# Attention stage: delay the low-part value product by one step and re-time the semaphores around pt_hi and pt_lo

A Trainium2 kernel in raw Bass, reviewed for correctness before it was run.

## The reference

~~~python
import math
import jax, jax.numpy as jnp
from jax import lax
import numpy as np
D_MODEL = 1024
BATCH = 1
SEQ = 2048
DEPTH = 1
N_META = 16
MLA_HEADS = 4
QK_NOPE_DIM = 128
QK_ROPE_DIM = 64
QK_HEAD_DIM = QK_NOPE_DIM + QK_ROPE_DIM
V_HEAD_DIM = 128
Q_LORA_RANK = 256
KV_LORA_RANK = 256
ROPE_THETA = 10000.0
Q_BLOCK = 128
DN_HEADS = 4
DN_HEAD_DIM = 128
DN_WIDTH = DN_HEADS * DN_HEAD_DIM
DN_CONV_WIDTH = 4
DN_CHUNK = 64
MIX_WIDTH = MLA_HEADS * V_HEAD_DIM + DN_WIDTH
IN_COLS = Q_LORA_RANK + KV_LORA_RANK + QK_ROPE_DIM + 3 * DN_WIDTH + DN_WIDTH + 2 * DN_HEADS
D_FF = 2816
FFN_CONV_WIDTH = 3
NORM_EPS = 1e-6
kernel_name = "hymba_mla_gdn_convglu_layer"
def _rmsnorm(x, w):
    xf = x.astype(jnp.float32)
    y = xf * lax.rsqrt(jnp.mean(xf * xf, axis=-1, keepdims=True) + NORM_EPS)
    return (y * w.astype(jnp.float32)).astype(x.dtype)
def _l2norm(x):
    return x * lax.rsqrt(jnp.sum(x * x, axis=-1, keepdims=True) + NORM_EPS)
def _causal_dwconv(x, w):
    width, channels = w.shape
    return lax.conv_general_dilated(
        x, w[:, None, :].astype(x.dtype), window_strides=(1,),
        padding=[(width - 1, 0)], dimension_numbers=("NWC", "WIO", "NWC"),
        feature_group_count=channels)
def _rope(x, pos):
    half = x.shape[-1] // 2
    inv_freq = ROPE_THETA ** (-jnp.arange(half, dtype=jnp.float32) / half)
    ang = pos.astype(jnp.float32)[:, None] * inv_freq[None, :]
    cos = jnp.cos(ang)[None, :, None, :]
    sin = jnp.sin(ang)[None, :, None, :]
    xf = x.astype(jnp.float32)
    x1, x2 = xf[..., :half], xf[..., half:]
    return jnp.concatenate([x1 * cos - x2 * sin, x1 * sin + x2 * cos], axis=-1).astype(x.dtype)
def _causal_attention(q, k, v):
    B, H, L, dq = q.shape
    dv = v.shape[-1]
    nb = -(-L // Q_BLOCK)
    Lp = nb * Q_BLOCK
    pad = ((0, 0), (0, 0), (0, Lp - L), (0, 0))
    q, k, v = jnp.pad(q, pad), jnp.pad(k, pad), jnp.pad(v, pad)
    scale = 1.0 / math.sqrt(dq)
    q_blocks = q.reshape(B, H, nb, Q_BLOCK, dq).transpose(2, 0, 1, 3, 4)
    key_pos = jnp.arange(Lp)
    def one_block(args):
        qb, start = args
        s = jnp.einsum("bhqd,bhkd->bhqk", qb, k).astype(jnp.float32) * scale
        q_pos = start + jnp.arange(Q_BLOCK)
        mask = key_pos[None, :] <= q_pos[:, None]
        p = jax.nn.softmax(jnp.where(mask, s, -jnp.inf), axis=-1)
        return jnp.einsum("bhqk,bhkd->bhqd", p.astype(v.dtype), v)
    out = lax.map(one_block, (q_blocks, jnp.arange(nb) * Q_BLOCK))
    return out.transpose(1, 2, 0, 3, 4).reshape(B, H, Lp, dv)[:, :, :L]
def _mla(q_lat, kv_lat, k_pe, pos, q_a_norm_w, w_q_b, kv_a_norm_w, w_kv_b,
         q_norm_w, k_norm_w, mla_out_norm_w):
    B, L, _ = q_lat.shape
    q = (_rmsnorm(q_lat, q_a_norm_w) @ w_q_b).reshape(B, L, MLA_HEADS, QK_HEAD_DIM)
    kv = (_rmsnorm(kv_lat, kv_a_norm_w) @ w_kv_b).reshape(B, L, MLA_HEADS, QK_NOPE_DIM + V_HEAD_DIM)
    k_nope, v = kv[..., :QK_NOPE_DIM], kv[..., QK_NOPE_DIM:]
    k = jnp.concatenate(
        [k_nope, jnp.broadcast_to(k_pe[:, :, None, :], (B, L, MLA_HEADS, QK_ROPE_DIM))], axis=-1)
    q = _rmsnorm(q, q_norm_w)
    k = _rmsnorm(k, k_norm_w)
    q = jnp.concatenate([q[..., :QK_NOPE_DIM], _rope(q[..., QK_NOPE_DIM:], pos)], axis=-1)
    k = jnp.concatenate([k[..., :QK_NOPE_DIM], _rope(k[..., QK_NOPE_DIM:], pos)], axis=-1)
    o = _causal_attention(q.transpose(0, 2, 1, 3), k.transpose(0, 2, 1, 3), v.transpose(0, 2, 1, 3))
    o = _rmsnorm(o.transpose(0, 2, 1, 3), mla_out_norm_w)
    return o.reshape(B, L, MLA_HEADS * V_HEAD_DIM)
def _chunk_gated_delta_rule(q, k, v, g, beta):
    B, H, T, dk = q.shape
    dv = v.shape[-1]
    C = DN_CHUNK
    N = T // C
    q = q * (1.0 / math.sqrt(dk))
    q = q.reshape(B, H, N, C, dk)
    k = k.reshape(B, H, N, C, dk)
    v = v.reshape(B, H, N, C, dv)
    g = jnp.cumsum(g.reshape(B, H, N, C), axis=-1)
    beta = beta.reshape(B, H, N, C)
    tri = jnp.tril(jnp.ones((C, C), dtype=bool))
    strict = jnp.tril(jnp.ones((C, C), dtype=jnp.float32), -1)
    decay = jnp.exp(jnp.where(tri, g[..., :, None] - g[..., None, :], -jnp.inf))
    k_beta = k * beta[..., None]
    v_beta = v * beta[..., None]
    a_strict = jnp.einsum("bhnid,bhnjd->bhnij", k_beta, k) * decay * strict
    eye = jnp.eye(C, dtype=jnp.float32)
    t_inv = lax.linalg.triangular_solve(
        eye + a_strict, jnp.broadcast_to(eye, a_strict.shape),
        left_side=True, lower=True, unit_diagonal=True)
    u = jnp.einsum("bhnij,bhnjd->bhnid", t_inv, v_beta)
    w = jnp.einsum("bhnij,bhnjd->bhnid", t_inv, k_beta * jnp.exp(g)[..., None])
    qk = jnp.einsum("bhnid,bhnjd->bhnij", q, k) * decay
    def step(S, inp):
        q_c, k_c, u_c, w_c, g_c, qk_c = inp
        v_new = u_c - jnp.einsum("bhcd,bhde->bhce", w_c, S)
        o = (jnp.einsum("bhcd,bhde->bhce", q_c * jnp.exp(g_c)[..., None], S)
             + jnp.einsum("bhij,bhje->bhie", qk_c, v_new))
        g_last = g_c[..., -1]
        S = (S * jnp.exp(g_last)[..., None, None]
             + jnp.einsum("bhcd,bhce->bhde", k_c * jnp.exp(g_last[..., None] - g_c)[..., None], v_new))
        return S, o
    to_scan = lambda t: jnp.moveaxis(t, 2, 0)
    S0 = jnp.zeros((B, H, dk, dv), jnp.float32)
    _, o = lax.scan(step, S0, (to_scan(q), to_scan(k), to_scan(u), to_scan(w), to_scan(g), to_scan(qk)))
    return jnp.moveaxis(o, 0, 2).reshape(B, H, T, dv)
def _gated_deltanet(qkv, z, a, b, dn_conv_w, dn_A_log, dn_dt_bias, dn_out_norm_w):
    B, L, _ = qkv.shape
    qkv = jax.nn.silu(_causal_dwconv(qkv, dn_conv_w)).astype(jnp.float32)
    heads = lambda t: t.reshape(B, L, DN_HEADS, DN_HEAD_DIM).transpose(0, 2, 1, 3)
    q = _l2norm(heads(qkv[..., :DN_WIDTH]))
    k = _l2norm(heads(qkv[..., DN_WIDTH:2 * DN_WIDTH]))
    v = heads(qkv[..., 2 * DN_WIDTH:])
    beta = jax.nn.sigmoid(b.astype(jnp.float32)).transpose(0, 2, 1)
    g = (-jnp.exp(dn_A_log.astype(jnp.float32))
         * jax.nn.softplus(a.astype(jnp.float32) + dn_dt_bias.astype(jnp.float32))).transpose(0, 2, 1)
    pad = (-N_META) % DN_CHUNK
    p4 = ((0, 0), (0, 0), (pad, 0), (0, 0))
    p3 = ((0, 0), (0, 0), (pad, 0))
    o = _chunk_gated_delta_rule(jnp.pad(q, p4), jnp.pad(k, p4), jnp.pad(v, p4),
                                jnp.pad(g, p3), jnp.pad(beta, p3))[:, :, pad:]
    o = _rmsnorm(o.transpose(0, 2, 1, 3), dn_out_norm_w)
    o = o * jax.nn.silu(z.reshape(B, L, DN_HEADS, DN_HEAD_DIM).astype(jnp.float32))
    return o.reshape(B, L, DN_WIDTH).astype(qkv.dtype if False else z.dtype)
def _conv_glu(h, w_gate, w_up, ffn_conv_w, ffn_conv_b, w_down):
    gate = _causal_dwconv(h @ w_gate, ffn_conv_w) + ffn_conv_b
    return (jax.nn.silu(gate) * (h @ w_up)) @ w_down
def setup_inputs(seed: int = 0) -> dict:
    key = jax.random.key(seed)
    ks = jax.random.split(key, 26)
    f32 = jnp.float32
    nrm = lambda k, shape, scale: jax.random.normal(k, shape, f32) * scale
    gain = lambda k, shape: 1.0 + 0.02 * jax.random.normal(k, shape, f32)
    Ld = DEPTH
    dt = jnp.exp(jax.random.uniform(ks[14], (Ld, DN_HEADS), f32, math.log(1e-3), math.log(1e-1)))
    return {
        "x": nrm(ks[0], (BATCH, SEQ, D_MODEL), 1.0),
        "meta_tokens": nrm(ks[1], (N_META, D_MODEL), 1.0),
        "attn_norm_w": gain(ks[2], (Ld, D_MODEL)),
        "w_in": nrm(ks[3], (Ld, D_MODEL, IN_COLS), D_MODEL ** -0.5),
        "q_a_norm_w": gain(ks[4], (Ld, Q_LORA_RANK)),
        "w_q_b": nrm(ks[5], (Ld, Q_LORA_RANK, MLA_HEADS * QK_HEAD_DIM), Q_LORA_RANK ** -0.5),
        "kv_a_norm_w": gain(ks[6], (Ld, KV_LORA_RANK)),
        "w_kv_b": nrm(ks[7], (Ld, KV_LORA_RANK, MLA_HEADS * (QK_NOPE_DIM + V_HEAD_DIM)), KV_LORA_RANK ** -0.5),
        "q_norm_w": gain(ks[8], (Ld, QK_HEAD_DIM)),
        "k_norm_w": gain(ks[9], (Ld, QK_HEAD_DIM)),
        "mla_out_norm_w": gain(ks[10], (Ld, V_HEAD_DIM)),
        "dn_conv_w": nrm(ks[11], (Ld, DN_CONV_WIDTH, 3 * DN_WIDTH), DN_CONV_WIDTH ** -0.5),
        "dn_A_log": jnp.log(jax.random.uniform(ks[12], (Ld, DN_HEADS), f32, 1.0, 16.0)),
        "dn_dt_bias": dt + jnp.log(-jnp.expm1(-dt)),
        "dn_out_norm_w": gain(ks[13], (Ld, DN_HEAD_DIM)),
        "w_out": nrm(ks[15], (Ld, MIX_WIDTH, D_MODEL), MIX_WIDTH ** -0.5),
        "ffn_norm_w": gain(ks[16], (Ld, D_MODEL)),
        "w_gate": nrm(ks[17], (Ld, D_MODEL, D_FF), D_MODEL ** -0.5),
        "w_up": nrm(ks[18], (Ld, D_MODEL, D_FF), D_MODEL ** -0.5),
        "ffn_conv_w": nrm(ks[19], (Ld, FFN_CONV_WIDTH, D_FF), FFN_CONV_WIDTH ** -0.5),
        "ffn_conv_b": nrm(ks[20], (Ld, D_FF), 0.01),
        "w_down": nrm(ks[21], (Ld, D_FF, D_MODEL), D_FF ** -0.5),
    }
def reference(x, meta_tokens, attn_norm_w, w_in, q_a_norm_w, w_q_b, kv_a_norm_w, w_kv_b,
              q_norm_w, k_norm_w, mla_out_norm_w, dn_conv_w, dn_A_log, dn_dt_bias,
              dn_out_norm_w, w_out, ffn_norm_w, w_gate, w_up, ffn_conv_w, ffn_conv_b, w_down):
    B = x.shape[0]
    meta = jnp.broadcast_to(meta_tokens[None].astype(x.dtype), (B, N_META, D_MODEL))
    h = jnp.concatenate([meta, x], axis=1)
    L = h.shape[1]
    pos = jnp.arange(L, dtype=jnp.int32)
    c1 = Q_LORA_RANK
    c2 = c1 + KV_LORA_RANK
    c3 = c2 + QK_ROPE_DIM
    c4 = c3 + 3 * DN_WIDTH
    c5 = c4 + DN_WIDTH
    c6 = c5 + DN_HEADS
    for l in range(DEPTH):
        u = _rmsnorm(h, attn_norm_w[l])
        proj = u @ w_in[l]
        q_lat, kv_lat, k_pe = proj[..., :c1], proj[..., c1:c2], proj[..., c2:c3]
        dn_qkv, dn_z = proj[..., c3:c4], proj[..., c4:c5]
        dn_a, dn_b = proj[..., c5:c6], proj[..., c6:]
        y_mla = _mla(q_lat, kv_lat, k_pe, pos, q_a_norm_w[l], w_q_b[l], kv_a_norm_w[l], w_kv_b[l],
                     q_norm_w[l], k_norm_w[l], mla_out_norm_w[l])
        y_dn = _gated_deltanet(dn_qkv, dn_z, dn_a, dn_b, dn_conv_w[l], dn_A_log[l], dn_dt_bias[l],
                               dn_out_norm_w[l])
        mixed = jnp.concatenate([y_mla, y_dn], axis=-1)
        h = h + mixed @ w_out[l]
        h = h + _conv_glu(_rmsnorm(h, ffn_norm_w[l]), w_gate[l], w_up[l], ffn_conv_w[l],
                          ffn_conv_b[l], w_down[l])
    return h[:, N_META:]
_drawn_inputs = setup_inputs
def setup_inputs(seed=0):
    import zlib
    import numpy as np
    out = dict(_drawn_inputs(seed))
    spreads = {}
    factors = {'q_a_norm_w': 4.972,
     'kv_a_norm_w': 2.909,
     'q_norm_w': 4.541,
     'k_norm_w': 4.69,
     'mla_out_norm_w': 11.256,
     'dn_out_norm_w': 21.721,
     'ffn_norm_w': 4.694,
     'ffn_conv_b': 27.318}
    for name, (base, spread) in spreads.items():
        noise = np.random.default_rng([zlib.crc32(name.encode()), seed]).standard_normal(out[name].shape)
        drawn = base * np.exp(spread * noise) if base else spread * noise
        out[name] = __import__('jax').numpy.asarray(drawn.astype(out[name].dtype))
    for name, factor in factors.items():
        out[name] = (out[name] * factor).astype(out[name].dtype)
    return out
~~~

## The kernel before

This version passed the check below.

Parts that the change does not touch are left out, as marked.

~~~python
import collections
from contextlib import ExitStack
import numpy as np
import concourse.bass as bass
from concourse import mybir
F32 = mybir.dt.float32
F32R = mybir.dt.float32r
ALU = mybir.AluOpType
ACT = mybir.ActivationFunctionType
AX = mybir.AxisListType
P = 128
SEQ = 2048
N_META = 16
L = N_META + SEQ
TILES = -(-L // P)
LP = TILES * P
D = 1024
KD = D // P
HEADS = 4
NOPE, ROPE, VD = 128, 64, 128
QK = NOPE + ROPE
HALF = ROPE // 2
LORA = 256
DNW = 512
CHUNK = 64
DN_PAD = (-N_META) % CHUNK
CHUNKS = (DN_PAD + L) // CHUNK
C_KPE = 2 * LORA
C_QKV = C_KPE + ROPE
C_Z = C_QKV + 3 * DNW
C_AB = C_Z + DNW
TOKW = 2 * LORA + DNW + ROPE + 2 * HEADS
D_FF = 2816
FT = D_FF // P
EPS = 1e-6
OUT_EARLY, OUT_SPLIT = 4, 3
REST_ROW, M_SKIP = 40, 32
OUT_STEPS = ("eps_set", "z_exp", "z_one", "squared", "summed", "log", "rooted", "gated", "yg_ready", "mixed", "turned", "m_half",
             "m_ready")
QW, KVW = HEADS * QK, HEADS * (NOPE + VD)
# ... lines 41 to 79 left out
class Room:
    def __init__(self, nc, ctx, stage, side="left"):
        self.nc, self.ctx, self.stage, self.side, self.made = nc, ctx, stage, side, []
    def sb(self, name, shape, dt=F32):
        return self.ctx.enter_context(self.nc.sbuf_tensor(f"{self.stage}_{name}", shape, dt, side=self.side))
    def ps(self, name, shape, dt=F32):
        return self.ctx.enter_context(self.nc.psum_tensor(f"{self.stage}_{name}", shape, dt))
    def sem(self, name):
        self.made.append(self.nc.alloc_semaphore(f"{self.stage}_{name}"))
# ... lines 89 to 101 left out
def stage_project(nc, A, S):
    with ExitStack() as ctx:
        r = Room(nc, ctx, "pj")
        PIECE = 368
        COLUMNS = ((0, 0, PIECE), (1, PIECE, PIECE), (2, 2 * PIECE, TOKW - 2 * PIECE))
# ... lines 107 to 123 left out
        LAT_TILE = TILES - 4
# ... lines 125 to 384 left out
def stage_qkv(nc, A, S):
    with ExitStack() as ctx:
        r = Room(nc, ctx, "qkv")
        KPE_RING = 6
# ... lines 389 to 438 left out
        W_PARTS = (slice(0, QW), slice(QW, QW + KVW))
# ... lines 440 to 724 left out
def gates(nc, ctx, A, S, bank, ident, id_made):
    r = Room(nc, ctx, "gt")
    W = NC * 2
# ... lines 728 to 812 left out
    def vectors(dve):
        n = [0]
        def step(ins, wait=True):
            n[0] += 1
            ins.then_inc(chain_v, 1)
# ... lines 818 to 851 left out
    def products(pe):
# ... lines 853 to 857 left out
        pe.matmul(pB[:, 0:W], only[0], gf, start=True, stop=True)
        pe.matmul(pB[:, W:2 * W], only[1], gf, start=True, stop=True).then_inc(sums, 1)
    def turn(pe):
        pe.wait_ge(chain_a, 5)
# ... lines 862 to 905 left out
def stage_conv(nc, A, S):
    with ExitStack() as ctx:
        r = Room(nc, ctx, "cv")
        MT, TAPS = CV_MT, CV_TAPS
        NG, CG = 2, 3
        N = L // (NG * CG)
        YW = DT * P
        TURNED = 2 * DNW // P
# ... lines 914 to 922 left out
        LAST_PARTS = ((0, 0, CG), (1, 0, CG - 1), (1, CG - 1, CG))
        FIRST_ROWS = N * CG // P * P
# ... lines 925 to 935 left out
        QUADS = [(q, list(b)) for q, b in enumerate(np.array_split(np.arange(DT), -(-DT // 4)))]
        NQ = len(QUADS)
        ACT_QUADS, DVE_QUADS = (NQ + 1) // 2, NQ // 2
# ... lines 939 to 941 left out
        LAST_PLACE = 2 * HEADS - 1
# ... lines 943 to 1132 left out
        def _(pe):
# ... lines 1134 to 1136 left out
            PASSES = ((w_hi, u_hi), (w_lo, u_hi), (w_hi, u_lo))
            LAST_TURN = (NG - 1, len(PASSES) - 1)
            FIRST_ORDER = {(0, 2): (1, 0), (1, 0): (1, 1), (1, 1): (0, 2)}
            def multiply(*turn_of):
                def run(t, s, u, late=False):
                    g, n_pass = FIRST_ORDER.get(turn_of, turn_of) if t == 0 else turn_of
                    if (t == 0 and turn_of == LAST_TURN) != late:
# ... lines 1144 to 1206 left out
AT_QB = 4
AT_GW = AT_QB * P
AT_GROUPS = SEQ // AT_GW
AT_ORDER = [(h, g) for h in range(HEADS) for g in range(AT_GROUPS)]
def at_key_part(g):
    return slice(N_META + AT_GW * g if g else 0, N_META + AT_GW * (g + 1))
CV_MT, CV_TAPS = 3 * DNW // P, 4
def cv_column(t):
    return (t + DNW // P) % CV_MT
BIG = 1e30
LEVELS = 6
DT = -(-CHUNKS // 2)
UNITS = 4
NC = 2 * DT
GLB, NGC, ED, BETA = range(4)
KINDS = 4
C2 = P // 2
HALVES = (slice(0, C2), slice(C2, P))
Q_LOG = -0.5 * float(np.log(P))
def stage_delta(nc, A, S):
    with ExitStack() as ctx:
        r = Room(nc, ctx, "dn")
        UH = UNITS * C2
        STEPS = LEVELS - 1
        LOADS = 3
        LATER_ROWS = L // 2 // P
        QUARTERS = ((0, 0), (1, 1), (0, 1), (1, 0))
# ... lines 1234 to 1257 left out
        ATTS = 3
# ... lines 1259 to 1405 left out
        def _(act):
# ... lines 1407 to 1437 left out
            def turned(t, s, u):
                act.wait_ge(bt_done[s], u + 1)
                act.wait_ge(x1_ready[1 - s], u + s)
                act.wait_ge(nt_ready[1 - s], STEPS * (u + s))
                act.activation(nn[:, 1, :, :], pB[:, 0:UH].rearrange("p (u n) -> p u n", n=C2), ACT.Copy).then_inc(bt_out[s], 1)
            def level(lv):
                def run(t, s, u):
                    for c in range(2):
                        act.wait_ge(p_done[c], STEPS * t + lv)
                        act.activation(pr[:, 2 * c:2 * c + 2, :], pP[c], ACT.Copy).then_inc(p_out[c], 1)
                return run
# ... lines 1449 to 1467 left out
        def _(dve):
# ... lines 1469 to 1486 left out
            def level(lv):
                def run(t, s, u):
                    for c in range(2):
                        dve.wait_ge(q_done[c], STEPS * t + lv)
                        if lv == 1:
                            dve.wait_ge(x1_ready[s], u + 1)
# ... lines 1493 to 1524 left out
        def _(pe):
# ... lines 1526 to 1554 left out
            def first(lv):
                def run(t, s, u):
                    if lv == 1:
                        pe.wait_ge(x0_ready[s], u + 1)
                    pe.wait_ge(nt_ready[s], STEPS * u + lv)
                    for c in range(2):
                        pe.wait_ge(x_step[c], STEPS * t + lv - 1)
                        if STEPS * t + lv > 1:
                            pe.wait_ge(p_out[c], STEPS * t + lv - 1)
                        for un in (2 * c, 2 * c + 1):
                            for rows in HALVES:
# ... lines 1566 to 1569 left out
            def second(lv):
                def run(t, s, u):
                    if lv == 1:
                        pe.wait_ge(x1_ready[s], u + 1)
                    for c in range(2):
                        pe.wait_ge(p_out[c], STEPS * t + lv)
                        for un in (2 * c, 2 * c + 1):
                            if lv < STEPS:
# ... lines 1578 to 1583 left out
            def final(t, s, u):
                pe.wait_ge(scaled[s], u + 1)
                pe.wait_ge(s_ready[1], t)
                for un in range(UNITS):
                    if un % 2 == 0:
                        pe.wait_ge(x_step[un // 2], STEPS * (t + 1))
                    for hh, half in QUARTERS:
                        rows, to = HALVES[hh], HALVES[half]
# ... lines 1592 to 1595 left out
                for un in range(UNITS):
                    for rows in HALVES:
                        m = pe.matmul(pU[rows, un, :], xx[s][rows, un, 1, :], vb[s][rows, un, :], start=True, stop=True)
                m.then_inc(u_done[s], 1)
            def predict(c):
                def run(t, s, u):
# ... lines 1602 to 1608 left out
                    for gg in range(2):
                        for hh, rows in enumerate(HALVES):
                            m = pe.matmul(pV[rows, gg, :], wt[s][:, hh, 2 * c + gg, :], st[c][:, 2 * gg + hh, :],
                                          start=True, stop=True)
                    m.then_inc(ws[c], 1)
                    if c == 0:
# ... lines 1615 to 1618 left out
                    for gg in range(2):
                        for hh, rows in enumerate(HALVES):
                            m = pe.matmul(pO[c][rows, gg, :], qt[s][:, 2 * c + gg, hh, :], st[c][:, 2 * gg + hh, :], start=(gg == 0),
                                          stop=False, skip_group_check=True)
                    m.then_inc(qs[c], 1)
                return run
            def update(c):
                def run(t, s, u):
                    pe.wait_ge(v_ready[c], t + 1)
                    pe.wait_ge(s_ready[1 - c], t + c)
                    for gg in range(2):
                        for hh, half in QUARTERS:
                            rows, to = HALVES[hh], HALVES[half]
                            m = pe.matmul(pS[hh][to, gg, :], kd[s][rows, 2 * c + gg, to], vn[c][rows, gg, :], start=True, stop=True)
                    m.then_inc(ks[c], 1)
                return run
            def outputs(c):
                def run(t, s, u):
                    if c == 0:
                        pe.wait_ge(qk_ready[s], u + 1)
                    for gg in range(2):
                        for hh, rows in enumerate(HALVES):
                            m = pe.matmul(pO[c][rows, gg, :], qk[t % ATTS][rows, 2 * c + gg, :], vn[c][rows, gg, :], start=False, stop=True,
                                          skip_group_check=True)
                    m.then_inc(o_done[c], 1)
                return run
# ... lines 1645 to 1647 left out
def stage_attention(nc, A, S):
    with ExitStack() as ctx:
        r = Room(nc, ctx, "at")
        QB, GW, GROUPS, ORDER, key_part = AT_QB, AT_GW, AT_GROUPS, AT_ORDER, at_key_part
        NG = len(ORDER)
        STEPS = [QB * (g + 1) + 1 for _, g in ORDER]
        SCALE = float(QK) ** -0.5
        NPS, NPT, NPX = 3, 3, 3
        WIDEST = [max(N_META + P * (QB * g + i + 1) for _, g in ORDER[x::2] for i in range(QB)) for x in range(2)]
        def cut(i):
# ... lines 1658 to 1661 left out
            for k in range(n):
                end = at + P * (base + (k >= n - extra)) + (N_META if k == 0 else 0)
                out.append((i % QB, k, at, end, k == n - 1))
                at = end
            return out
        PIECES = [[x for i in range(QB * g, QB * g + QB) for x in cut(i)] for g in range(GROUPS)]
        PB = [sum(len(PIECES[g]) for _, g in ORDER[:n]) for n in range(NG + 1)]
        SB = [sum(STEPS[:n]) for n in range(NG + 1)]
        SLACK = [3] + [4] * (GROUPS - 1)
        def issued(n, m):
            if n + 1 == NG:
                return []
            count, room = len(PIECES[ORDER[n + 1][1]]), STEPS[n] - SLACK[ORDER[n][1]]
            return [k for k in range(count) if k * room // count == m]
        def finished(n, m):
            return [PIECES[ORDER[n + 1][1]][k][0] for k in issued(n, m) if PIECES[ORDER[n + 1][1]][k][4]]
        def turns(n, m):
            out = []
            if m == 0:
                out = [(n, 1), (n, 2)]
            elif m + 2 < STEPS[n]:
                out = ([(n - 1, None)] if m == 1 and n else []) + [(n, m + 2)]
            if m == STEPS[n] - 1 and n + 1 < NG:
                out.append((n + 1, 0))
            return out
        TURN = {x: i for i, x in enumerate([(0, 0)] + [x for n in range(NG) for m in range(STEPS[n]) for x in turns(n, m)]
                                           + [(NG - 1, None)])}
        SPLITS = [("k", 0), ("kr", 0), ("k", 1), ("kr", 1), ("v", 0), ("k", 2), ("kr", 2), ("v", 1),
                  ("k", 3), ("kr", 3), ("v", 2), ("v", 3)]
        NS = len(SPLITS)
        EARLY = 5
        SPLIT_AT = {}
# ... lines 1694 to 1698 left out
        def split_count(h, what, g):
            return NS * h + SPLITS.index((what, g)) + 1
        def first_tile(m):
            return max(m - 1, 0)
        k_hi = [S["wo_m"][0], r.sb("k_hi1", [P, L], F32R)]
# ... lines 1704 to 1707 left out
        vm_raw = S["at_vm_raw"]
        vm = r.sb("vm", [P, HEADS, 2, VD], F32R)
        qkm, qkm_rope = S["at_qkm"], S["at_qkm_rope"]
        sm = [r.sb(f"sm{i}", [N_META, HEADS, N_META]) for i in range(4)]
        sm_stat = r.sb("sm_stat", [N_META, 3, HEADS])
        sm_turned = r.sb("sm_turned", [N_META, HEADS, N_META])
        om = r.sb("om", [N_META, HEADS, VD])
        q_hi = [r.sb(f"q_hi{i}", [P, GW], F32R) for i in range(2)]
        q_lo, qr_lo = S["at_q_lo"], S["at_qr_lo"]
        qr_hi = [r.sb(f"qr_hi{i}", [P, GW], F32R) for i in range(2)]
        rows = [[r.sb(f"row{i}_{j}", [P, WIDEST[i] - P * (QB - 1 - j)]) for j in range(QB)] for i in range(2)]
        pt_hi = [r.sb(f"pt_hi{i}", [P, GW], F32R) for i in range(NPX)]
        pt_lo = [r.sb(f"pt_lo{i}", [P, GW], F32R) for i in range(NPX)]
        most = [r.sb(f"most{i}", [P, QB, 8]) for i in range(2)]
        stat = [r.sb(f"stat{i}", [P, 3, QB]) for i in range(2)]
        oT = [r.sb(f"oT{i}", [P, GW]) for i in range(2)]
        o_sb = [r.sb("o_sb0", [P, QB, VD]), S["wo_o_sb"]]
        ident = S["ident"]
        mask = r.sb("mask", [P, P])
# ... lines 1727 to 1730 left out
        NST = 3 * 2 * HEADS
        out_st, eps = S["at_rest"][:, 0:NST].rearrange("p (x h) -> p x h", x=3), S["at_rest"][:, NST:NST + 1]
        step = S["wo_step"]
        LAST_HEAD = GROUPS * (HEADS - 1)
        pS = [r.ps(f"pS{i}", [P, 512]) for i in range(NPS)]
        pT = [r.ps(f"pT{i}", [P, QB, P]) for i in range(NPT)]
        pO = [r.ps(f"pO{i}", [P, GW]) for i in range(2)]
        id_made, mask_made, m_loaded = S["id_made"], r.sem("mask_made"), S["at_m_loaded"]
        vm_clear = r.sem("vm_clear")
# ... lines 1740 to 1743 left out
        qk_done, s_out, max_step, maxed, p_ready = (r.sem(x) for x in ("qk_done", "s_out", "max_step", "maxed", "p_ready"))
        t_done, hi_done, t_used, pv_done = (r.sem(x) for x in ("t_done", "hi_done", "t_used", "pv_done"))
        o_copied, inverted, o_done, m_stored = (r.sem(x) for x in ("o_copied", "inverted", "o_done", "m_stored"))
        stored = [r.sem("stored0"), S["wo_stored"]]
        block = ctx.enter_context(nc.Block())
        @block.sync
        def _(sp):
            def load_q(n):
                h, g = ORDER[n]
                s = n % 2
                cols = slice(N_META + GW * g, N_META + GW * (g + 1))
                if n >= 2:
                    sp.wait_ge(qk_done, PB[n - 1])
# ... lines 1757 to 1759 left out
            def load_part(h, what, g):
# ... lines 1761 to 1763 left out
                if what == "v":
                    if h >= 2:
                        sp.wait_ge(pv_done, SB[GROUPS * (h - 1)])
                    at = N_META + GW * g
                    sp.dma_start(f(v[s][:, QB * g:QB * g + QB, 1, :]),
                                 S["v"][h, at:at + GW, :].rearrange("(j p) d -> p j d", p=P)).then_inc(loaded[what][g], 16)
                elif what == "k":
                    if h >= 2:
# ... lines 1772 to 1793 left out
            for half, of in ((1, S["o_dn"][DN_PAD + P:DN_PAD + 2 * P, :]), (0, S["o_mla"][P:2 * P, :])):
                sp.dma_start(S["wo_y1"][:, half * HEADS:(half + 1) * HEADS, :], of.rearrange("t (h d) -> t h d", d=P)).then_inc(
                    S["wo_y_loaded"][1], 16)
            h, g = ORDER[NG - 1]
            at = N_META + GW * g
            sp.wait_ge(o_done, NG)
            sp.dma_start(S["o_mla"][at:at + GW, h * VD:h * VD + VD].rearrange("(i p) d -> p i d", p=P),
                         o_sb[(NG - 1) % 2][:, :, :]).then_inc(S["wo_stored_last"], 16)
        @block.gpsimd
        def _(pool):
            pool.memset(f(vm[:, :, :, :]), 0.0).then_inc(vm_clear, 1)
            pool.memset(mask[:, :], 0.0).then_inc(mask_made, 1)
            pool.wait_ge(mask_made, 1)
# ... lines 1807 to 1828 left out
            pool.dma_start(S["o_mla"][0:N_META, :].rearrange("t (h d) -> t h d", d=VD), om[:, :, :]).then_inc(m_stored, 16)
            for n, (h, g) in enumerate(ORDER):
                at = N_META + GW * g
                if n == NG - 1:
                    break
                pool.wait_ge(o_done, n + 1)
                pool.dma_start(S["o_mla"][at:at + GW, h * VD:h * VD + VD].rearrange("(i p) d -> p i d", p=P),
                               o_sb[n % 2][:, :, :]).then_inc(stored[n % 2], 16)
                if n == 4:
# ... lines 1838 to 1848 left out
        def _(act):
# ... lines 1850 to 1858 left out
            def split(h, x):
                (what, g), s = SPLITS[x], h % 2
                cols, js = key_part(g), slice(QB * g, QB * g + QB)
                act.wait_ge(loaded[what][g], (32 if what == "kr" else 16) * (h + 1))
                if what == "v":
                    if h >= 2:
                        act.wait_ge(pv_done, SB[GROUPS * (h - 1)])
                    o = act.activation(v[s][:, js, 0, :], f(v[s][:, js, 1, :]), ACT.Copy)
                elif what == "k":
# ... lines 1868 to 1875 left out
            def exp(n, i):
                g = ORDER[n][1]
                w = N_META + P * (QB * g + i + 1)
                act.wait_ge(maxed, QB * n + i + 1)
                row, st = rows[n % 2][i], stat[n % 2]
                act.activation(row[:, 0:w], row[:, 0:w], ACT.Exp, bias=st[:, 0, i:i + 1],
                               accum_out=st[:, 1, i:i + 1]).then_inc(p_ready, 1)
            def hi(n, m):
                x, at = SB[n] + m, P * first_tile(m - QB * ORDER[n][1])
                act.wait_ge(t_done, TURN[n, m] + 1)
                if x >= NPX:
                    act.wait_ge(pv_done, x - NPX + 1)
                act.activation(pt_hi[x % NPX][:, at:GW], pT[TURN[n, m] % NPT][:, :, :].rearrange("p i n -> p (i n)")[:, at:GW],
                               ACT.Copy).then_inc(hi_done, 1)
            def outputs(n):
                act.wait_ge(pv_done, SB[n + 1])
                if n >= 2:
                    act.wait_ge(t_done, TURN[n - 2, None] + 1)
                act.activation(oT[n % 2][:, :], pO[n % 2][:, :], ACT.Copy).then_inc(o_copied, 1)
            def first_weights(k):
                act.wait_ge(S["wo_loaded"][k], 16)
                act.wait_ge(qk_done, PB[LAST_HEAD])
                act.wait_ge(pv_done, SB[LAST_HEAD])
                act.activation(first_w[k][0], S["wo_raw"][:, k, :], ACT.Copy).then_inc(S["wo_w_half"], 1)
            def first_gate(i):
# ... lines 1901 to 1920 left out
            FIRST = {(13, 8): lambda: first_weights(0), (14, 2): lambda: first_weights(1), (14, 3): lambda: first_weights(2),
# ... lines 1922 to 1927 left out
            act.wait_ge(vm_clear, 1)
            act.activation(vm[0:N_META, :, 0, :], vm_raw[:, :, :], ACT.Copy).then_inc(vm_half, 1)
            act.wait_ge(meta_dve, 3)
            act.activation(sm[2][:, :, :], sm[1][:, :, :], ACT.Exp).then_inc(meta_act, 1)
            for x in range(2, EARLY):
                split(0, x)
            act.wait_ge(meta_pe, 2)
            act.activation(sm_turned[:, :, :], pO[1][0:N_META, 0:HEADS * N_META].rearrange("p (h n) -> p h n", h=HEADS),
                           ACT.Copy).then_inc(meta_act, 1)
            for i in range(QB):
                exp(0, i)
            act.wait_ge(meta_pe, 3)
            act.activation(om[:, :, :], pO[0][0:N_META, :].rearrange("p (h d) -> p h d", h=HEADS), ACT.Copy).then_inc(meta_act, 1)
            split_q(1)
            hi(0, 0)
            for n in range(NG):
                for m in range(STEPS[n]):
                    if m == 0 and n:
                        outputs(n - 1)
# ... lines 1947 to 1960 left out
        def _(dve):
# ... lines 1962 to 1969 left out
            def split(h, x):
                (what, g), s = SPLITS[x], h % 2
                cols, js = key_part(g), slice(QB * g, QB * g + QB)
                dve.wait_ge(kv_half, NS * h + x + 1)
                if what == "v":
                    o = dve.tensor_tensor(v[s][:, js, 1, :], f(v[s][:, js, 1, :]), f(v[s][:, js, 0, :]), ALU.subtract)
                elif what == "k":
                    o = dve.tensor_tensor(k_lo[s][:, cols], f(k_lo[s][:, cols]), f(k_hi[s][:, cols]), ALU.subtract)
                else:
                    low = HALVES[1]
                    o = dve.tensor_tensor(kr[s][low, cols], kr_raw[low, cols], f(kr[s][low, cols]), ALU.subtract)
                o.then_inc(kv_split, 1)
            def scores(n, k):
                g = ORDER[n][1]
                i, c, at, end, last = PIECES[g][k]
                x = PB[n] + k
                bank, row = pS[x % NPS], rows[n % 2][i]
                if k == 0 and n >= 2:
                    dve.wait_ge(t_done, TURN[n - 2, STEPS[n - 2] - 1] + 1)
                    dve.wait_ge(p_ready, QB * (n - 1))
                dve.wait_ge(qk_done, x + 1)
                whole = end - at - (P if last else 0)
                o = None
                if whole:
                    o = dve.tensor_scalar(row[:, at:at + whole], bank[:, 0:whole], SCALE, None, ALU.mult, ALU.max,
                                          accum_out=most[n % 2][:, i, c:c + 1])
                if last:
                    o = dve.scalar_tensor_tensor(out=row[:, end - P:end], in0=bank[:, whole:whole + P], scalar=SCALE,
                                                 in1=mask[:, :], op0=ALU.mult, op1=ALU.add)
                o.then_inc(s_out, 1)
                if last:
                    full = c + 1 if whole else c
                    t = QB * n + i
                    dve.wait_ge(s_out, x + 1)
                    dve.tensor_reduce(most[n % 2][:, i, full:full + 1], row[:, end - P:end], AX.X, ALU.max).then_inc(max_step, 1)
                    dve.wait_ge(max_step, t + 1)
                    dve.tensor_reduce(stat[n % 2][:, 0, i:i + 1], most[n % 2][:, i, 0:full + 1], AX.X, ALU.max,
                                      negate=True).then_inc(maxed, 1)
            def lo(n, m):
                x, at = SB[n] + m, P * first_tile(m - QB * ORDER[n][1])
                dve.wait_ge(hi_done, x + 1)
                dve.tensor_tensor(pt_lo[x % NPX][:, at:GW],
                                  pT[TURN[n, m] % NPT][:, :, :].rearrange("p i n -> p (i n)")[:, at:GW],
                                  f(pt_hi[x % NPX][:, at:GW]), ALU.subtract).then_inc(t_used, 1)
            def inverse(n):
                dve.wait_ge(p_ready, QB * (n + 1))
                dve.reciprocal(stat[n % 2][:, 2, :], stat[n % 2][:, 1, :]).then_inc(inverted, 1)
            def norm(n):
                dve.wait_ge(t_done, TURN[n, None] + 1)
                dve.wait_ge(inverted, n + 1)
                if n >= 2:
                    dve.wait_ge(stored[n % 2], 16 * (n // 2))
                dve.tensor_tensor(o_sb[n % 2][:, :, :], pT[TURN[n, None] % NPT][:, :, :],
                                  stat[n % 2][:, 2, :].unsqueeze(2).to_broadcast([P, QB, VD]), ALU.mult).then_inc(o_done, 1)
            def first_weights(k):
                dve.wait_ge(S["wo_w_half"], k + 1)
                dve.tensor_tensor(first_w[k][1], S["wo_raw"][:, k, :], f(first_w[k][0]), ALU.subtract).then_inc(S["wo_w_ready"], 1)
            def first_gate(i):
                dve.wait_ge(step["z_exp"], i + 1)
                dve.tensor_scalar(ez[i], ez[i], 3e38, 1.0, ALU.min, ALU.add).then_inc(step["z_one"], 1)
                dve.wait_ge(step["z_one"], i + 1)
                dve.reciprocal(ez[i], ez[i]).then_inc(S["wo_z_inv"][i], 1)
            def first_sums():
                dve.wait_ge(step["squared"], 1)
                dve.tensor_reduce(out_st[:, 0, :], sq.rearrange("p (h d) -> p h d", d=P), AX.X, ALU.add).then_inc(step["summed"], 1)
            def first_scale():
                dve.wait_ge(step["yg_ready"], 1)
                dve.wait_ge(step["rooted"], 1)
                dve.tensor_tensor(mix.rearrange("p (h d) -> p h d", d=P), yg.rearrange("p (h d) -> p h d", d=P),
                                  out_st[:, 2, :].unsqueeze(2).to_broadcast([P, 2 * HEADS, P]), ALU.mult).then_inc(step["mixed"], 1)
            def first_lo():
                dve.wait_ge(step["m_half"], 2)
                for i in range(2):
                    part = slice(4 * i, 4 * i + 4)
                    o = dve.tensor_tensor(m_lo[0][:, part, :], pS[i][:, :].rearrange("p (k n) -> p k n", n=P),
                                          f(m_hi[0][:, part, :]), ALU.subtract)
                o.then_inc(step["m_ready"], 1)
            FIRST = {(13, 8): lambda: first_weights(0), (14, 2): lambda: first_weights(1), (14, 3): lambda: first_weights(2),
                     (14, 5): lambda: first_gate(0), (14, 7): first_sums, (14, 11): first_scale, (15, 2): lambda: first_gate(1),
                     (15, 6): first_lo}
            dve.memset(eps[:, :], EPS).then_inc(step["eps_set"], 1)
# ... lines 2051 to 2053 left out
            dve.wait_ge(meta_pe, 1)
            dve.scalar_tensor_tensor(out=sm[0][:, :, :], in0=pO[0][0:N_META, 0:HEADS * N_META].rearrange("p (h n) -> p h n", h=HEADS),
                                     scalar=SCALE, in1=mask[0:N_META, 0:N_META].unsqueeze(1).to_broadcast([N_META, HEADS, N_META]),
                                     op0=ALU.mult, op1=ALU.add).then_inc(meta_dve, 1)
# ... lines 2058 to 2073 left out
            dve.wait_ge(vm_half, 1)
            dve.tensor_tensor(vm[0:N_META, :, 1, :], vm_raw[:, :, :], f(vm[0:N_META, :, 0, :]), ALU.subtract).then_inc(vm_ready, 1)
            split_q(1)
            lo(0, 0)
            for n in range(NG):
                for m in range(STEPS[n]):
                    for tn, tm in turns(n, m):
                        if tm is None:
# ... lines 2082 to 2094 left out
            norm(NG - 1)
        @block.tensor
        def _(pe):
            pe.wait_ge(id_made, 2)
            def scores(n, k):
                h, g = ORDER[n]
                i, c, at, end, last = PIECES[g][k]
                s, x = n % 2, PB[n] + k
                cols, keys = slice(i * P, i * P + P), slice(at, end)
                bank = pS[x % NPS][:, 0:end - at]
                if k == 0:
                    pe.wait_ge(q_ready, n + 1)
                    pe.wait_ge(kv_split, split_count(h, "kr", g))
                if x >= NPS:
                    pe.wait_ge(s_out, x - NPS + 1)
                pairs = ((q_hi[s], k_hi[h % 2]), (q_hi[s], k_lo[h % 2]), (q_lo[s], k_hi[h % 2]),
                         (qr_hi[s], kr[h % 2]), (qr_lo[s], kr[h % 2]))
                for y, (a, w) in enumerate(pairs):
                    t = pe.matmul(bank, a[:, cols], w[:, keys], start=(y == 0), stop=(y == len(pairs) - 1))
                t.then_inc(qk_done, 1)
            def turn(n, m):
                x = TURN[n, m]
                if x >= NPT:
                    pe.wait_ge(t_used, x - NPT + 1 - outs_until(x - NPT))
                    if outs_until(x - NPT):
                        pe.wait_ge(o_done, outs_until(x - NPT))
                if m is None:
                    pe.wait_ge(o_copied, n + 1)
                    for i in range(QB):
                        t = pe.transpose(pT[x % NPT][:, i, :], oT[n % 2][:, i * P:i * P + P], ident[:, :])
                else:
                    if m == 0:
                        pe.wait_ge(p_ready, QB * (n + 1))
                    at = N_META + P * (m - 1) if m else 0
                    for i in range(first_tile(m - QB * ORDER[n][1]), QB):
                        t = pe.transpose(pT[x % NPT][:, i, :], rows[n % 2][i][:, at:at + P], ident[:, :])
                t.then_inc(t_done, 1)
            def outs_until(x):
                return len([n for n in range(NG) if TURN[n, None] <= x])
            def values(n, m):
                h, g = ORDER[n]
                x, at = SB[n] + m, P * first_tile(m - QB * g)
                pe.wait_ge(t_used, x + 1)
                if m == 0:
                    if n == 0:
                        pe.wait_ge(vm_ready, 1)
                        pe.wait_ge(meta_act, 3)
                    if n >= 2:
                        pe.wait_ge(o_copied, n - 1)
                    v_hi, v_lo = vm[:, h, 0, :], vm[:, h, 1, :]
                else:
                    if m == QB * g + 1:
                        pe.wait_ge(kv_split, split_count(h, "v", g))
                    v_hi, v_lo = v[h % 2][:, m - 1, 0, :], v[h % 2][:, m - 1, 1, :]
                for y, (a, p) in enumerate(((v_hi, pt_hi), (v_lo, pt_hi), (v_hi, pt_lo))):
                    t = pe.matmul(pO[n % 2][:, at:GW], a, p[x % NPX][:, at:GW], start=(m == 0 and y == 0),
                                  stop=(m == STEPS[n] - 1 and y == 2), skip_group_check=True)
                t.then_inc(pv_done, 1)
            def first_turn():
                pe.wait_ge(step["mixed"], 1)
                pe.wait_ge(s_out, PB[NG])
                for k in range(KD):
                    t = pe.transpose(pS[k // 4][:, k % 4 * P:k % 4 * P + P], mix[:, k * P:k * P + P], ident[:, :])
                t.then_inc(step["turned"], 1)
            pe.wait_ge(m_loaded, 80)
            for h in range(HEADS):
                cols = slice(h * N_META, h * N_META + N_META)
                pe.matmul(pO[0][0:N_META, cols], qkm[:, 0, h, :], qkm[:, 1, h, :], start=True, stop=False)
                t = pe.matmul(pO[0][0:N_META, cols], qkm_rope[:, 0, h, :], qkm_rope[:, 1, h, :], start=False, stop=True)
            t.then_inc(meta_pe, 1)
            for k in range(len(PIECES[0])):
                scores(0, k)
            pe.wait_ge(meta_dve, 6)
            for h in range(HEADS):
                t = pe.transpose(pO[1][0:N_META, h * N_META:h * N_META + N_META], sm[3][:, h, :], ident[0:N_META, 0:N_META])
            t.then_inc(meta_pe, 1)
            pe.wait_ge(meta_act, 2)
            for h in range(HEADS):
                t = pe.matmul(pO[0][0:N_META, h * VD:h * VD + VD], sm_turned[:, h, :], vm_raw[:, h, :], start=True, stop=True)
            t.then_inc(meta_pe, 1)
            turn(0, 0)
            for n in range(NG):
                for m in range(STEPS[n]):
                    for tn, tm in turns(n, m):
                        turn(tn, tm)
                    for k in issued(n, m):
                        scores(n + 1, k)
                    values(n, m)
                    if (n, m) == (NG - 1, 4):
                        first_turn()
            turn(NG - 1, None)
def out_weights(S):
    k_lo, v = S["at_k_lo"], S["at_v"]
    rows = [k_lo[:, i * D:(i + 1) * D] for i in range(2)] + [
        v[:, 4 * i:4 * i + 4, :, :].rearrange("p j x d -> p (j x d)") for i in range(4)]
    return [(rows[i], rows[OUT_SPLIT + i]) for i in range(OUT_SPLIT)]
# ... lines 2191 to 2205 left out
def out_parts(nc, ctx, mem, A, S):
    r = Room(nc, mem, "ot")
    NH = 2 * HEADS
    REST = L - (TILES - 1) * P
# ... lines 2210 to 2217 left out
    T_RING = 3
# ... lines 2219 to 2227 left out
    U_RING = 6
    GAP = 8
    U_AT = [4 * D + GAP, 0, D, 2 * D, 5 * D + GAP, 3 * D]
# ... lines 2231 to 2235 left out
    U_SPARE = 2
    AT_START = OUT_EARLY + 2
    w_raw = [w_raws[:, i % OUT_EARLY, :] for i in range(AT_START)] + [
        u[U_SPARE + i][:, :, :].rearrange("p k n -> p (k n)") for i in range(KD - AT_START)]
    JOINED = [x for half in (0, 1024) for x in range(half // P, (half + 512 + N_META - 1) // P + 1)]
    T_SLOT = (0, 1, 2, 0, 1, 2, 0, 1, 0, 1)
# ... lines 2242 to 2256 left out
    LAST_GROUP = (N_META + AT_GW * (AT_GROUPS - 1)) // P
# ... lines 2258 to 2510 left out
PAIRS = FT // 2
UNITS_7 = 7
STRASSEN = (("M1", "A11", "B11"), ("M6", "S2", "T2"), ("M2", "A12", "B21"), ("M5", "S1", "T1"), ("M7", "S3", "T3"),
            ("M4", "A22", "T4"), ("M3", "S4", "B22"))
GS_ORDER = ("S1", "S2", "S3", "S4", "A11", "A12", "A22")
TD_ORDER = (0, 2, 1, 3)
Down = collections.namedtuple("Down", "loads first_a scalar split_a first_b vector tensor second_split second_count")
def down_parts(nc, ctx, A, S, pM, mem, after, U, bank_out):
    r = Room(nc, ctx, "fd")
    N = 512
    TILE_PAIRS = 8
    BANKS = 8
    A_RING, RAW_RING, Y_RING = 3, 8, 5
# ... lines 2524 to 2532 left out
    GROUPS = ((0, 2), (1, 4), (3, 6), (5,))
# ... lines 2534 to 2541 left out
    E = len(work)
    B_ORDER = [i for group in GROUPS for i in group]
    NB = len(B_ORDER)
    B_LAST = [at[(i, TILE_PAIRS - 1)] for i in B_ORDER]
    B_AT = {0: (1,), **{B_LAST[b - 2] + 1: (b,) for b in range(2, NB)}}
    OUT_CORNER = {2: (0, 0), 3: (1, 1), 6: (0, 1), 5: (1, 0)}
# ... lines 2548 to 2720 left out
def gate_up_parts(nc, ctx, A, S, out):
    r = Room(nc, ctx, "fu")
    B = 512
    HALVES_K = KD // 2
    TAPS = 3
    HALO = TAPS - 1
    SETS = 2 * PAIRS
    PHASES = 2 * SETS
    RING = 6
    AHEAD = RING - 1
    TAPS_BANK = 1
    BANKS = 8
    POOL_SPLITS = (5, 6)
    FIRST_SPLITS = UNITS_7 - len(POOL_SPLITS)
    UNIT = HALVES_K * B
# ... lines 2736 to 2763 left out
    GROUPS = 4
    GW = P // GROUPS
# ... lines 2766 to 2785 left out
    ROW_A, ROW_B = slice(0, P), slice(P, 2 * P)
# ... lines 2787 to 2803 left out
    G_CORNERS = ((0, 0, "A11"), (1, 0, "A12"), (1, 1, "A22"))
    U = UNITS_7 * PHASES
    LAST = U - UNITS_7
# ... lines 2807 to 2809 left out
    A_SIZE = PAIRS * P
# ... lines 2811 to 3429 left out
SCRATCH = {
# ... lines 3431 to 3436 left out
_INS = ["x", "meta_tokens", "attn_norm_w", "w_in", "q_a_norm_w", "w_q_b", "kv_a_norm_w", "w_kv_b", "q_norm_w",
# ... lines 3438 to 3443 left out
def declare(nc, arrays):
    A = {name: nc.dram_tensor(f"in_{name}", arrays[f"in_{name}"].shape, F32, kind="ExternalInput").ap()
         for name in _INS + ["rope"]}
    A["out"] = nc.dram_tensor("out", (1, SEQ, D), F32, kind="ExternalOutput").ap()
    S = {name: nc.dram_tensor(f"scr_{name}", shape, F32, kind="Internal").ap() for name, shape in SCRATCH.items()}
# ... lines 3449 to 3459 left out
~~~

## The change

The value product of each attention step uses three matmuls: two on the rounded weights `pt_hi` and one on the remainder `pt_lo`. The change lets PE start the first two as soon as ACT has written `pt_hi`. The `pt_lo` product is issued one step later, so the Vector subtraction leaves PE's critical path. The last step of a group also issues its own low product, and `lo` gains a wait on `pv_done` so that a `pt_lo` slot is not overwritten before its delayed reader.

~~~diff
--- before.py
+++ after.py
@@ -2007,8 +2007,10 @@
                                       negate=True).then_inc(maxed, 1)
             def lo(n, m):
                 x, at = SB[n] + m, P * first_tile(m - QB * ORDER[n][1])
                 dve.wait_ge(hi_done, x + 1)
+                if x >= NPX:
+                    dve.wait_ge(pv_done, x - NPX + 2)
                 dve.tensor_tensor(pt_lo[x % NPX][:, at:GW],
                                   pT[TURN[n, m] % NPT][:, :, :].rearrange("p i n -> p (i n)")[:, at:GW],
                                   f(pt_hi[x % NPX][:, at:GW]), ALU.subtract).then_inc(t_used, 1)
             def inverse(n):
@@ -2130,12 +2132,19 @@
                         t = pe.transpose(pT[x % NPT][:, i, :], rows[n % 2][i][:, at:at + P], ident[:, :])
                 t.then_inc(t_done, 1)
             def outs_until(x):
                 return len([n for n in range(NG) if TURN[n, None] <= x])
+            def values_low(n, m):
+                h, g = ORDER[n]
+                x, at = SB[n] + m, P * first_tile(m - QB * g)
+                pe.wait_ge(t_used, x + 1)
+                v_hi = v[h % 2][:, m - 1, 0, :] if m else vm[:, h, 0, :]
+                return pe.matmul(pO[n % 2][:, at:GW], v_hi, pt_lo[x % NPX][:, at:GW], start=False, stop=(m == STEPS[n] - 1),
+                                 skip_group_check=True)
             def values(n, m):
                 h, g = ORDER[n]
                 x, at = SB[n] + m, P * first_tile(m - QB * g)
-                pe.wait_ge(t_used, x + 1)
+                pe.wait_ge(hi_done, x + 1)
                 if m == 0:
                     if n == 0:
                         pe.wait_ge(vm_ready, 1)
                         pe.wait_ge(meta_act, 3)
@@ -2145,11 +2154,15 @@
                 else:
                     if m == QB * g + 1:
                         pe.wait_ge(kv_split, split_count(h, "v", g))
                     v_hi, v_lo = v[h % 2][:, m - 1, 0, :], v[h % 2][:, m - 1, 1, :]
-                for y, (a, p) in enumerate(((v_hi, pt_hi), (v_lo, pt_hi), (v_hi, pt_lo))):
-                    t = pe.matmul(pO[n % 2][:, at:GW], a, p[x % NPX][:, at:GW], start=(m == 0 and y == 0),
-                                  stop=(m == STEPS[n] - 1 and y == 2), skip_group_check=True)
+                for y, a in enumerate((v_hi, v_lo)):
+                    t = pe.matmul(pO[n % 2][:, at:GW], a, pt_hi[x % NPX][:, at:GW], start=(m == 0 and y == 0), stop=False,
+                                  skip_group_check=True)
+                if m:
+                    t = values_low(n, m - 1)
+                if m == STEPS[n] - 1:
+                    t = values_low(n, m)
                 t.then_inc(pv_done, 1)
             def first_turn():
                 pe.wait_ge(step["mixed"], 1)
                 pe.wait_ge(s_out, PB[NG])
~~~

## The check

The check is the build for the chip, then a run in the instruction-level simulator with its race detector on. The run must end, and the outputs must be finite and agree with the reference within bounds. The ways it can end:

A. it passes
B. a data race: two accesses to the same memory (SBUF, PSUM or DRAM) that nothing orders, a PSUM bank conflict among them
C. a semaphore race: a wait that different increments can meet, or an increment or clear that is not ordered with a wait and can change what the wait sees
D. deadlock or hang: instructions wait on each other for ever, whether the build finds the cycle, the simulator stops, or the run times out
E. NaN or inf turns up in an output or on the way
F. wrong values: finite, but they differ from the reference by more than the check allows
G. a read of memory that was never written or still holds another tile's data, or an access out of bounds
H. the build refuses the kernel: no space, an operand or instruction that the hardware rules do not allow, or a check of the builder such as low-precision accumulation
I. the chip stops the program with an error

## The review, before the run

**What `pv_done` means now.** `values(n, m)` increments it once, as before. A count of x+1 now covers the high products of x but the low product only of x-1, except at a group's last step, where both are included.

**pt_lo (DVE writes, PE reads).** The low product of x-3 runs inside values x-2, or earlier at a group end. `dve.wait_ge(pv_done, x - NPX + 2)` asks for x-1, so values x-2 is complete. The slot is safe. The read side has `pe.wait_ge(t_used, x + 1)` in `values_low`.

**pt_hi (ACT writes, PE and DVE read).** `hi` waits for `pv_done` x-2, which no longer implies that `lo` of x-3 has read the slot. Another path closes this. `turn` waits on `t_used` for the pT bank three turns back, and `hi` waits for that turn's `t_done`. A None turn between only makes the `t_used` wait stricter. Safe.

**pT.** `t_used` still follows `hi_done`, so both readers are finished before reuse. Safe.

**pO.** Only the (m = 0, y = 0) matmul has start, over all GW columns. The Trainium skill's PSUM page says later writes without that flag add where the bits are set, so reordering the low products keeps the sum. `outputs` waits for `SB[n + 1]`, which includes the final low product. v reloads also wait for group-end counts. Safe.

**Numerics, dtypes, shapes.** The operands and column ranges are the same and only the fp32 addition order changes. Safe.

**Progress (least trust).** At step (n, m) DVE walks `turns(n, m)`, which names (n, m+2). `lo(n, m+2)` has x = SB[n]+m+2, so its new wait asks for `pv_done` ≥ SB[n]+m+1: `values(n, m)` of the same step must be finished. Before the change it needed only `values(n, m-1)`, through `hi`.

On PE the same step runs the turns, then `for k in issued(n, m): scores(n + 1, k)`, and only then `values(n, m)`. Each score waits `pe.wait_ge(s_out, x - NPS + 1)` with NPS = 3. A fourth score in one step therefore needs DVE to have drained the first score of that same step.

Batch sizes follow from a 512-column bank:
- Group g=0 has 1+1+1+2 = 5 pieces, and g=1 has 2+2+2+3 = 9.
- After g=0, room is 5-3 = 2, so `k * 2 // 9` gives 5 pieces at m=0 and 4 at m=1.
- After g=1 the batches are 3, 3, 2, 3, 2. After g=2 they are at most 2, and after g=3 one. These fit.

Step (0,0) passes because x = 1 and 2 skip the new wait. In step (0,1):
- PE does turn(0,3), then scores(1,5), (1,6) and (1,7). The global piece numbers start at PB[1] = 5, so scores(1,8) is piece 13 and waits for `s_out` ≥ 11.
- DVE has drained 5+5 = 10 pieces. Its next work is `lo(0,3)`, x = 3, which waits for `pv_done` ≥ 2.
- `pv_done` is 1. The second increment is `values(0,1)`, behind scores(1,8) in PE's stream.
- The eleventh `s_out` is DVE's scores(1,5), behind `lo(0,3)`.

Each engine waits for the other. ACT cannot help: `hi(0,3)` needs only `pv_done` ≥ 1. Heads 1 to 3 would meet the same cycle at (4,0), (8,0) and (12,0), where five scores precede `values`.

The one open point is the DVE loop body, which is partly left out. Its first visible statement is `for tn, tm in turns(n, m):`, matching PE's turns-then-scores order. Only DVE scores placed ahead of `lo` would break the cycle. Nothing unordered is reached before the stall.

Chances: A 9%, B 3%, C 1%, D 83%, E 1%, F 1%, G 1%, H 1%, I 0%.

Forecast: D.

## The result

The version deadlocked.

~~~text
DeadlockException: Deadlock detected!
simulate(): machine quiescent with 27 timeline(s) still parked — deadlock:
  core 0 I-14736: parked on SemWait { wait: SyncWait { sync_type: semaphore, id: 217, ant_name: Some("at_qk_done"), wait_mode: sem_ge_imm, wait_value: Some(14), wait_reg: None }, receive_overhead_ns: 0 }
  core 0 I-14913: parked on SemWait { wait: SyncWait { sync_type: semaphore, id: 111, ant_name: Some("at_o_done"), wait_mode: sem_ge_imm, wait_value: Some(1), wait_reg: None }, receive_overhead_ns: 8 }
  core 0 I-15021: parked on SemWait { wait: SyncWait { sync_type: semaphore, id: 105, ant_name: Some("at_t_done"), wait_mode: sem_ge_imm, wait_value: Some(5), wait_reg: None }, receive_overhead_ns: 4 }
  core 0 I-15982: parked on SemWait { wait: SyncWait { sync_type: semaphore, id: 108, ant_name: Some("at_pv_done"), wait_mode: sem_ge_imm, wait_value: Some(2), wait_reg: None }, receive_overhead_ns: 7 }
  core 0 I-15984: parked on DeviceAcquire { device: Engine { engine: DVE, component: WAIT_STAGE }, role: OTHER, parts: DeviceParts { mask: 65535, mode: 0 } }
  core 0 I-15985: parked on DeviceAcquire { device: Engine { engine: DVE, component: WAIT_STAGE }, role: OTHER, parts: DeviceParts { mask: 65535, mode: 0 } }
  core 0 I-15987: parked on DeviceAcquire { device: Engine { engine: DVE, component: WAIT_STAGE }, role: OTHER, parts: DeviceParts { mask: 65535, mode: 0 } }
  core 0 I-15989: parked on DeviceAcquire { device: Engine { engine: DVE, component: WAIT_STAGE }, role: OTHER, parts: DeviceParts { mask: 65535, mode: 0 } }
  core 0 I-15991: parked on DeviceAcquire { device: Engine { engine: DVE, component: WAIT_STAGE }, role: OTHER, parts: DeviceParts { mask: 65535, mode: 0 } }
  core 0 I-15993: parked on DeviceAcquire { device: Engine { engine: DVE, component: WAIT_STAGE }, role: OTHER, parts: DeviceParts { mask: 65535, mode: 0 } }
  core 0 I-15995: parked on DeviceAcquire { device: Engine { engine: DVE, component: WAIT_STAGE }, role: OTHER, parts: DeviceParts { mask: 65535, mode: 0 } }
  core 0 I-15996: parked on DeviceAcquire { device: Engine { engine: DVE, component: WAIT_STAGE }, role: OTHER, parts: DeviceParts { mask: 65535, mode: 0 } }
  core 0 I-16003: parked on DeviceAcquire { device: Engine { engine: DVE, component: ISSUE_QUEUE }, role: OTHER, parts: DeviceParts { mask: 65535, mode: 0 } }
  core 0 I-17511: parked on DeviceAcquire { device: Engine { engine: PE, component: WAIT_STAGE }, role: OTHER, parts: DeviceParts { mask: 65535, mode: 0 } }
  core 0 I-17511: park
~~~

## The repair

A later version passed the same check. Against the failing version:

~~~diff
--- before.py
+++ after.py
@@ -2184,21 +2184,21 @@
             pe.wait_ge(meta_act, 2)
             for h in range(HEADS):
                 t = pe.matmul(pO[0][0:N_META, h * VD:h * VD + VD], sm_turned[:, h, :], vm_raw[:, h, :], start=True, stop=True)
             t.then_inc(meta_pe, 1)
             turn(0, 0)
             for n in range(NG):
                 for m in range(STEPS[n]):
                     for tn, tm in turns(n, m):
                         turn(tn, tm)
+                    values(n, m)
                     for k in issued(n, m):
                         scores(n + 1, k)
-                    values(n, m)
                     if (n, m) == (NG - 1, 4):
                         first_turn()
             turn(NG - 1, None)
 def out_weights(S):
     k_lo, v = S["at_k_lo"], S["at_v"]
     rows = [k_lo[:, i * D:(i + 1) * D] for i in range(2)] + [
         v[:, 4 * i:4 * i + 4, :, :].rearrange("p j x d -> p (j x d)") for i in range(4)]
     return [(rows[i], rows[OUT_SPLIT + i]) for i in range(OUT_SPLIT)]
 def out_first(S):
~~~

## Why

**Lines at fault.** The new wait in `lo`, `dve.wait_ge(pv_done, x - NPX + 2)`, meets a PE loop that still put `for k in issued(n, m): scores(n + 1, k)` ahead of `values(n, m)`.

**Code order on PE.** In step (0,1), PE issues turn(0,3), then scores(1,5) to scores(1,8), then values(0,1). The four scores follow from `k * room // count` with count 9 and room 5-3 = 2, which gives k = 0..4 at m=0 and k = 5..8 at m=1. With PB[1] = 5 these four are pieces 10 to 13.

**Code order on DVE.** The turns come first, so `lo(0,3)` stands ahead of DVE's scores(1,5) to scores(1,8). Before them, steps up to (0,0) drained pieces 0 to 9, so `s_out` is 10.

**Who waits for whom.**
- DVE at `lo(0,3)` has x = 3 and needs `pv_done` ≥ 2. `values(0,0)` gives the first increment. The second belongs to `values(0,1)`, later in PE's stream than scores(1,8).
- PE at scores(1,8) has x = 13 and NPS = 3, so it needs `s_out` ≥ 11. The eleventh increment is DVE's scores(1,5), later in DVE's stream than `lo(0,3)`.

Neither can move.

**The tool's lines fit.**
- The wait on `at_pv_done` with value 2 is DVE's at `lo(0,3)`, and DVE instructions are queued behind it. ACT's only candidate for that value in the printed code is `hi(0,4)`, which first waits for `t_done`.
- `at_t_done` with value 5 is that `hi(0,4)`: TURN[0,4] is 4, and PE has not reached that turn.
- `at_qk_done` with value 14 matches SP's `load_q(3)`, since PB[2] = 5+9 = 14. It shows that piece 13 never finished.
- `at_o_done` with value 1 matches Pool waiting to store the first group.

The last three are victims of the stall.

**Why the earlier kernel ran.** `lo(0,3)` followed `hi(0,3)`, which asks for `pv_done` ≥ 1, that is `values(0,0)` of the step before. The new wait asks for the `values` of the same step.

**The repair.** Its only edit moves `values(n, m)` above the score loop. PE now reaches `values(0,1)` after turn(0,3). It needs `hi_done` ≥ 2, `kv_split` ≥ 5 for the first part of v and, for the low product of step 0, `t_used` ≥ 1; none of these depends on `lo(0,3)`, as the pass bears out for the `kv_split` order that is left out. Then `pv_done` becomes 2, `lo(0,3)` runs, DVE drains piece 10, and scores(1,8) proceeds.

This cures the cycle: the same check passed with every wait still in place. The move also covers (4,0), (8,0) and (12,0), where `lo(n,2)` waits for `values(n,0)` behind five scores (not run in the failing version, which stopped earlier).

The wait itself was not wrong. Except at a group's end, where it comes earlier, the low product of x-3 is issued inside `values` of x-2, whose completion is `pv_done` = x-1, exactly x - NPX + 2. Lowering it by one would let DVE overwrite `pt_lo` before its delayed reader (not run).

**Not settled.** The printed message ends before PE's own wait, so `s_out` ≥ 11 comes from the code. The DVE loop body is partly left out, so that its scores follow `lo` is inferred from the visible turns and the stall. The effect of the reordering on speed is not shown.

## On a chip

A chip would be expected to hang as well, because the cycle is in the two engines' in-order programs and their semaphore counts, not in a rule of the checker. The Trainium skill's page on debugging hangs lists an unsatisfiable set of semaphore waits as a cause, and its TensorE page calls VectorE's queue strict FIFO and lets TensorE pull forward only weight loads. No chip run is shown.

## The review in hindsight

The forecast was right, and it named the pair that stopped. The deciding step was turning the new wait into a statement about loop position: "so its new wait asks for `pv_done` ≥ SB[n]+m+1: `values(n, m)` of the same step must be finished." The review then counted the scores ahead of that `values` against the three score banks, found scores(1,8) as piece 13 needing `s_out` ≥ 11, and DVE's supply stopped at 10 behind `lo(0,3)`. The tool's `at_pv_done` value of 2 and `at_qk_done` value of 14 agree with those counts.

The review also tried step (0,0) and showed why it passes, which placed the first failure correctly. It kept the buffer question apart from the progress question: the wait is the right guard for `pt_lo`, and the repair left it untouched. The order of DVE's work was marked as the open point, fairly, since part of that loop is left out.

## What to carry to other kernels

When a product is delayed by one step, the wait that guards its buffer's reuse moves one step later too; work out which step's instruction provides that count. If it is now the same step, list what the providing engine issues ahead of it, and check that none of it needs work the waiting engine does after the wait. Do this with real batch sizes against the ring: in step (0,1) the first three scores had banks that DVE had already drained, and the fourth closed the cycle. The cure may be to move the provider earlier and keep a correct guard as it is.
